# A change to a kernel

A Trainium2 kernel in Tile for eight cores. Each change is traced through the code before it is run; then its result is given, and at the end why.

## The inputs

From the reference program:

~~~python
D_MODEL = 1024
BATCH = 1
SEQ = 512
DEPTH = 2
GDN_HEADS = 8
GDN_HEAD_DIM = 128
GDN_WIDTH = GDN_HEADS * GDN_HEAD_DIM
CONV_K = 4
GDN_CHUNK = 64
DSA_HEADS = 8
DSA_HEAD_DIM = 128
DSA_WIDTH = DSA_HEADS * DSA_HEAD_DIM
IDX_HEADS = 8
IDX_HEAD_DIM = 64
TOPK_MAX = 256
DSA_QBLK = 64
ROPE_THETA = 10000.0
FF_DIM = -(-8 * D_MODEL // (3 * 256)) * 256
NORM_EPS = 1e-6
IN_SIZES = (
    3 * GDN_WIDTH,
    GDN_WIDTH,
    GDN_HEADS,
    GDN_HEADS,
    3 * DSA_WIDTH,
    IDX_HEADS * IDX_HEAD_DIM,
    IDX_HEAD_DIM,
    IDX_HEADS,
    D_MODEL,
    D_MODEL,
)
IN_COLS = 3 * GDN_WIDTH + GDN_WIDTH + 2 * GDN_HEADS + 3 * DSA_WIDTH + IDX_HEADS * IDX_HEAD_DIM + IDX_HEAD_DIM + IDX_HEADS + 2 * D_MODEL
kernel_name = "hybrid_gdn_dsa_gated_block"
_drawn_inputs = setup_float32
def setup_float32(seed: int = 0) -> dict:
    key = jax.random.key(0)
    ks = jax.random.split(key, 15)
    f32 = jnp.float32
    def normal(k, shape, scale):
        return jax.random.normal(k, shape, f32) * scale
    def gain(k, shape):
        return 1.0 + 0.02 * jax.random.normal(k, shape, f32)
    x = normal(ks[0], (BATCH, SEQ, D_MODEL), 1.0)
    norm_mix = gain(ks[1], (DEPTH, D_MODEL))
    w_in = normal(ks[2], (DEPTH, D_MODEL, IN_COLS), D_MODEL ** -0.5)
    conv_w = normal(ks[3], (DEPTH, CONV_K, 3 * GDN_WIDTH), CONV_K ** -0.5)
    a_log = jnp.log(jax.random.uniform(ks[4], (DEPTH, GDN_HEADS), f32, minval=1.0, maxval=16.0))
    dt = jnp.exp(jax.random.uniform(ks[5], (DEPTH, GDN_HEADS), f32, minval=math.log(1e-3), maxval=math.log(1e-1)))
    dt_bias = dt + jnp.log(-jnp.expm1(-dt))
    gdn_norm = gain(ks[6], (DEPTH, GDN_HEAD_DIM))
    w_out_gdn = normal(ks[7], (DEPTH, GDN_WIDTH, D_MODEL), GDN_WIDTH ** -0.5)
    w_out_dsa = normal(ks[8], (DEPTH, DSA_WIDTH, D_MODEL), DSA_WIDTH ** -0.5)
    w_o = normal(ks[9], (DEPTH, D_MODEL, D_MODEL), D_MODEL ** -0.5)
    norm_ffn = gain(ks[10], (DEPTH, D_MODEL))
    w_gate_up = normal(ks[11], (DEPTH, D_MODEL, 2 * FF_DIM), D_MODEL ** -0.5)
    w_down = normal(ks[12], (DEPTH, FF_DIM, D_MODEL), FF_DIM ** -0.5)
    norm_final = gain(ks[13], (D_MODEL,))
    return {"x": x, "norm_mix": norm_mix, "w_in": w_in, "conv_w": conv_w, "a_log": a_log,
            "dt_bias": dt_bias, "gdn_norm": gdn_norm, "w_out_gdn": w_out_gdn, "w_out_dsa": w_out_dsa,
            "w_o": w_o, "norm_ffn": norm_ffn, "w_gate_up": w_gate_up, "w_down": w_down,
            "norm_final": norm_final}
def setup_float32(seed=0):
    import zlib
    import numpy as np
    out = dict(_drawn_inputs(seed))
    spreads = {}
    factors = {'gdn_norm': 4.998, 'norm_final': 7.504, 'norm_ffn': 3.983}
    for name, (base, spread) in spreads.items():
        noise = np.random.default_rng([zlib.crc32(name.encode()), seed]).standard_normal(out[name].shape)
        drawn = base * np.exp(spread * noise) if base else spread * noise
        out[name] = __import__('jax').numpy.asarray(drawn.astype(out[name].dtype))
    for name, factor in factors.items():
        out[name] = (out[name] * factor).astype(out[name].dtype)
    return out
def setup_inputs():
    return {k: jnp.asarray(v).astype(jnp.bfloat16) for k, v in setup_float32(0).items()}
~~~

## The kernel

This version passes the check below. Parts that the changes do not touch are left out, as marked.

~~~python
import math
import numpy as np
import ml_dtypes
import concourse.bass as bass
from concourse import mybir
AF = mybir.ActivationFunctionType
ALU = mybir.AluOpType
BF = mybir.dt.bfloat16
F32 = mybir.dt.float32
G8 = [list(range(8))]
PSUM = bass.MemoryType.PSUM
NEG = -1e30
O_Z, O_A, O_QKVB, O_QI, O_KI, O_WI, O_GA, O_GB = 3072, 4096, 4112, 7184, 7696, 7760, 7768, 8792
# ... lines 14 to 19 left out
def _consts():
    bf = ml_dtypes.bfloat16
    c = {}
    ident = np.eye(128, dtype=np.float32)
    j = np.arange(128)
    triu = (j[:, None] <= j[None, :]).astype(np.float32)
    strict = np.where(j[:, None] < j[None, :], 0.0, NEG).astype(np.float32)
    incl = np.where(j[:, None] <= j[None, :], 0.0, NEG).astype(np.float32)
    lev = []
# ... lines 29 to 31 left out
    r128 = np.zeros((128, 128), np.float32)
    for m in range(64):
        r128[m + 64, m] = -1.0
        r128[m, m + 64] = 1.0
    r64 = np.zeros((128, 128), np.float32)
    for h in range(2):
        for m in range(32):
            r64[h * 64 + m + 32, h * 64 + m] = -1.0
            r64[h * 64 + m, h * 64 + m + 32] = 1.0
    sel0 = np.zeros((128, 128), np.float32)
    sel1 = np.zeros((128, 128), np.float32)
    for q in range(64):
# ... lines 44 to 50 stand in the diff
        swap[q, q + 64] = 1.0
        swap[q + 64, q] = 1.0
    dsel = np.zeros((128, 64), np.float32)
    for q in range(128):
        dsel[q, q % 64] = 1.0
    c["cf"] = np.concatenate([ident, np.ones((128, 128), np.float32), triu, swap, dsel], axis=1).astype(np.float32)
    def rope(dim):
        inv = (1.0 / (10000.0 ** (np.arange(0, dim, 2, dtype=np.float32) / dim))).astype(np.float32)
        ang = np.arange(512, dtype=np.float32)[:, None] * inv[None, :]
# ... lines 60 to 75 left out
def bcast(ap, n, at):
    sh = list(ap.shape)
    return ap.unsqueeze(at).broadcast_to(sh[:at] + [n] + sh[at:])
def kernel(tc, ins, outs):
# ... lines 80 to 83 left out
    V, S, P, T = nc.vector, nc.scalar, nc.gpsimd, nc.tensor
    C = _consts()
    dC = {k: nc.inline_tensor(v, name="c_" + k) for k, v in C.items()}
    pid = nc.sync.partition_id()
    pidv = nc.vector.partition_id()
    LN = "natural_log_exp_and_others"
    ET = mybir.EngineType
    SYNC = mybir.DependencyInfo(mybir.DependencyClass.Sync, mybir.DependencyReason.DATA)
    with ExitStack() as es:
        cp = es.enter_context(tc.sbuf_pool(name="const", bufs=1))
# ... lines 94 to 99 left out
        def psa(shape=(128, 512), dt=F32):
            return pa.tile(list(shape), dt, tag="a", name="psa")
        def psg(shape=(128, 512), dt=F32):
            return pg.tile(list(shape), dt, tag="g", name="psg")
        def psc(shape=(128, 8, 64), dt=F32):
            return pc.tile(list(shape), dt, tag="c", name="psc")
        last = [None]
        def mm(o, lhsT, rhs, **kw):
            last[0] = T.matmul(o, lhsT, rhs, **kw)
        def tr(o, i, idn):
            last[0] = T.transpose(o, i, idn)
        def dma(o, i, after=None):
            r = nc.sync.dma_start(out=o, in_=i)
            if after is not None:
                tc.add_manual_dep(r.ins, after.ins.name, SYNC, reason="pace")
            return r
        def exchange(dst, src, **kw):
            with tc.collective(replica_groups=G8, shared_outs=[dst], sems=1) as cc:
                (recv,) = cc.sems
                cc.remote_dma_broadcast_einops(dst, src, remote_sem=recv, **kw)
                cc.wait_inc(recv, 16, acquire=[dst])
        loads = deque()
        def pump(n, after=None):
            for _ in range(min(n, len(loads))):
                loads.popleft()(after if after is not None else last[0])
        fillers = deque()
        def fill(n):
            while n > 0 and fillers:
                try:
                    next(fillers[0])
                    n -= 1
                except StopIteration:
                    fillers.popleft()
        def drain(gen):
            for _ in gen:
                pass
        x_sb = ap.tile([64, 1024], BF, tag="t2k", name="x_sb", bufs=7)
        dma(x_sb[:], ins["x"][0])
# ... lines 138 to 157 stand in the diff
            q = []
            def t(name, shape):
                def mk():
                    if name not in w:
# ... lines 162 to 164 left out
            def add(tile, dst, src):
                def go(after):
                    dma(dst(tile()), src, after)
                q.append(go)
            qi = t("wqi", [128, 8, 648])
            a = t("wa", [128, 8, 4, 128])
            b = t("wb", [128, 8, 2, 128])
            vb = t("wvab", [128, 8, 130])
            ab = t("wab", [128, 8, 16])
# ... lines 174 to 191 stand in the diff
                src = ins[nm][l].rearrange("(k p) n -> p k n", p=128)
                for qq in range(4):
                    add(o, lambda x, qq=qq: x[:, 2 * qq:2 * qq + 2, :], src[:, 2 * qq:2 * qq + 2, :])
            gu = t("wgu", [128, 8, 2, FC])
            gsrc = ins["w_gate_up"][l].rearrange("(k p) n -> p k n", p=128)
            for s in range(2):
                for hh in range(2):
                    add(gu, lambda x, s=s, hh=hh: x[:, 4 * hh:4 * hh + 4, s, :], gsrc[:, 4 * hh:4 * hh + 4, bass.ds(pid * FC + s * FF, FC)])
            dn = t("wdn", [128, 3, 1024])
            for kt in range(3):
                n = min(128, FC - kt * 128)
                add(dn, lambda x, kt=kt, n=n: x[:n, kt, :], ins["w_down"][l, kt * 128:kt * 128 + n, :])
# ... lines 204 to 216 stand in the diff
        ropea = cp.tile([128, 4, 512], BF, name="ropea")
        hT = [cp.tile([128, 4, 64], F32, name="hT%d" % i) for i in range(2)]
        xps = psa((128, 8, 64), BF)
        for k in range(8):
            tr(xps[:, k, :], x_sb[:, k * 128:(k + 1) * 128], ident[0:64, 0:64])
        for hh in range(2):
# ... lines 223 to 230 stand in the diff
        hgn = cp.tile([128, 2], F32, name="hgn")
        eps1 = cp.tile([128, 1], F32, name="eps1")
        V.memset(eps1[:], EPS)
        eps4 = cp.tile([128, 1], F32, name="eps4")
        V.memset(eps4[:], 4 * EPS)
        nea = cp.tile([128, 2], F32, name="nea")
        dtb = cp.tile([128, 2], F32, name="dtb")
        cdiag = [None, None]
        Yn = [[cp.tile([128, 2, 128], BF, name="Yn%d%d" % (li, hh)) for hh in range(2)] for li in range(7)]
        def build_cdiag(l):
# ... lines 241 to 247 stand in the diff
                self.hg = ap.tile([128, 8, 64], F32, tag="t2k", name="nhg", bufs=7)
                self.ss = psc((128, 64))
            def half(self, i):
                sq = ap.tile([128, 4, 64], BF, tag="nsq", name="nsq", bufs=2)
                S.activation(sq[:], hT[i][:], AF.Square)
                V.tensor_tensor(self.hg[:, 4 * i:4 * i + 4, :], hT[i][:], bcast(self.gain[:, 4 * i:4 * i + 4], 64, 2), op=ALU.mult)
                for k in range(4):
                    mm(self.ss[:], ones, sq[:, k, :], start=(i == 0 and k == 0), stop=(i == 1 and k == 3))
# ... lines 256 to 266 left out
        for l in range(2):
# ... lines 268 to 271 left out
            exchange(hnE[:], hn[:], repeat="R p k f -> S p R k f")
            qips = psa((128, 4, 64))
            for p in range(4):
                for k in range(8):
                    mm(qips[:, p, :], w["wqi"][:, k, p * 128:(p + 1) * 128], hn[:, k, :], start=(k == 0), stop=(k == 7))
            wips = psg((128, 8))
            for k in range(8):
# ... lines 279 to 293 stand in the diff
                        P.memset(Yn[li][hh][:], 0.0)
            for i in range(2):
                V.tensor_copy(w["wvab"][:, :, 128 + i:129 + i], w["wab"][:, :, bass.ds(pidv + 8 * i, 1)])
            qib = mx_.tile([128, 4, 64], BF, tag="qib", name="qib")
            S.copy(qib[:], qips[:])
# ... lines 299 to 301 left out
            for hh in range(2):
# ... lines 303 to 306 left out
            qrps = psa((128, 4, 64))
            mm(qrps[:], r64, qib[:], start=True, stop=True)
            qt1 = mx_.tile([128, 4, 64], F32, tag="qt1", name="qt1")
            V.tensor_tensor(qt1[:], qips[:], bcast(ropeq[:, 0, :], 4, 1), op=ALU.mult)
            qt2 = mx_.tile([128, 4, 64], F32, tag="qt2", name="qt2")
            V.tensor_tensor(qt2[:], qrps[:], bcast(ropeq[:, 1, :], 4, 1), op=ALU.mult)
            qbd = mx_.tile([128, 4, 2, 64], BF, tag="qbd", name="qbd")
            V.memset(qbd[:], 0.0)
            for hh in range(2):
# ... lines 316 to 322 stand in the diff
            xc = mx_.tile([128, 3, 516], BF, tag="xc", name="xc")
            V.memset(xc[:, :, 0:4], 0.0)
            Vt = [mx_.tile([128, 2, 128], BF, tag="Vt%d" % hh, name="Vt") for hh in range(2)]
            Wt = [mx_.tile([128, 2, 128], BF, tag="Wt%d" % hh, name="Wt") for hh in range(2)]
            for hh in range(2):
                P.tensor_copy(Vt[hh][:], bcast(ident, 2, 1))
                P.tensor_copy(Wt[hh][:], bcast(ident, 2, 1))
            y = mx_.tile([128, 3, 512], BF, tag="y", name="y")
            zs = mx_.tile([128, 512], BF, tag="zs", name="zs")
            qg = mx_.tile([128, 3, 512], BF, tag="qg", name="qg")
            kv = ap.tile([128, 1024], BF, tag="t2k", name="kv", bufs=7)
# ... lines 334 to 336 left out
            def proj(wt):
                pr = psa()
                for k in range(8):
                    mm(pr[:], wt[:, k, :], hnE[:, :, k, :], start=(k == 0), stop=(k == 7))
                    if k % 2 == 1 and k < 7:
                        yield pr
                yield pr
            def p_a(s):
# ... lines 345 to 360 stand in the diff
                kib = mx_.tile([128, 512], BF, tag="t1k", name="kib", bufs=6)
                S.copy(kib[:], kips[:])
                kt1 = ap.tile([128, 512], F32, tag="t2k", name="kt1", bufs=7)
                V.tensor_tensor(kt1[:], kips[:], ropei[:, 0, :], op=ALU.mult)
                yield
                krps = psa()
                mm(krps[:], r64, kib[:], start=True, stop=True)
                kt2 = ap.tile([128, 512], F32, tag="t2k", name="kt2", bufs=7)
                V.tensor_tensor(kt2[:], krps[:], ropei[:, 1, :], op=ALU.mult)
                kiT = mx_.tile([128, 512], BF, tag="t1k", name="kiT", bufs=6)
                kiTs.append(kiT)
                V.tensor_tensor(kiT[:], kt1[:], kt2[:], op=ALU.add)
            def logits():
                for p in range(4):
                    lg = psa()
                    mm(lg[:], qbd[:, p].rearrange("p a b -> p (a b)"), kiTs[0][:], start=True, stop=True)
                    S.activation(rl[:, p, :], lg[:], AF.Relu)
                    yield
            def scores():
                scps = psa((128, 256))
                for hf in range(2):
                    for p in range(4):
                        mm(scps[64 * hf:64 * hf + 64, :], wd[:, p, :], rl[:, p, hf * 256:hf * 256 + 256], start=(p == 0), stop=(p == 3))
                    yield
                V.tensor_tensor(score[:], scps[:], cbias[:], op=ALU.add)
                dvef.append(topk())
            def rope_b(s, dst, ci):
                for bps in proj(w["wb"][:, :, s, :]):
                    yield
                bb = mx_.tile([128, 512], BF, tag="t1k", name="bb", bufs=6)
                S.copy(bb[:], bps[:])
                t1 = ap.tile([128, 512], F32, tag="t2k", name="bt1", bufs=7)
# ... lines 393 to 396 left out
                t2 = ap.tile([128, 512], F32, tag="t2k", name="bt2", bufs=7)
                V.tensor_tensor(t2[:], rps[:], ropea[:, ci + 1, :], op=ALU.mult)
                V.tensor_tensor(dst, t1[:], t2[:], op=ALU.add)
            def p_kb():
                yield from rope_b(1, kv[:, 0:512], 0)
                kvE_.append(ap.tile([128, 8, 1024], BF, tag="kvE", name="kvE"))
                exchange(kvE_[0][:], kv[:], repeat="R p f -> S p R f")
            def p_g():
# ... lines 405 to 422 stand in the diff
                wk = mx_.tile([128, 256], F32, tag="wk", name="wk")
                cur = score
                for r in range(16):
                    V.max(top[:, 8 * r:8 * r + 8], cur[:])
                    yield
# ... lines 428 to 436 left out
                V.tensor_reduce(thr[:], mx[:], axis=mybir.AxisListType.X, op=ALU.min)
                V.tensor_scalar(thr[:], thr[:], -1e29, None, op0=ALU.max)
                V.tensor_scalar(bias[:], score[:], thr[:], -1e38, op0=ALU.is_lt, op1=ALU.mult)
            def tk(n):
                while n > 0 and dvef:
                    try:
                        next(dvef[0])
                        n -= 1
# ... lines 445 to 452 stand in the diff
                vab.append(vp)
                for t in range(2):
# ... lines 455 to 467 stand in the diff
            S.activation(spa[:], spa[:], AF.Ln, bias=1.0)
# ... lines 469 to 522 stand in the diff
                S.activation(eu[:, sl], rk[:, sl], AF.Exp, bias=colk[:, c:c + 1])
# ... lines 524 to 565 stand in the diff
                for hh in range(2):
                    yp = psg((128, 2, 64))
                    yps.append(yp)
                    for c in range(2):
                        sl = slice((2 * hh + c) * 128, (2 * hh + c) * 128 + 128)
# ... lines 571 to 577 stand in the diff
                    for c in range(2):
                        wodd = cview(Wt[hh][:, c, :], b, 1)
                        mm(wps[:, c, :], ident, wodd, start=(c == 0), stop=False, skip_group_check=True)
                        mm(wps[:, c, :], Yn[li][hh][:, c, :], wodd, start=False, stop=True, skip_group_check=True)
                    if li < 6:
                        vp = psg((128, 2, 64))
                        for c in range(2):
                            mm(vp[:, c, :], Wt[hh][:, c, :], cview(Yn[li][hh][:, c, :], b, 0), start=True, stop=True)
                        vv = view(Vt[hh][:], b, 0)
                        V.tensor_tensor(vv, vv, vp[:].rearrange("p c (n b) -> p c n b", b=b), op=ALU.add)
# ... lines 588 to 633 stand in the diff
                vn = psg((128, 128))
                mm(vn[:], Wt[c // 2][:, c % 2, :], vt[:, c, :], start=True, stop=(c == 0))
                if c > 0:
                    mm(vn[:], nw[:, sl], St[:], start=False, stop=True)
                vnb = mx_.tile([128, 128], BF, tag="vnb", name="vnb", bufs=2)
# ... lines 639 to 646 stand in the diff
                    if c == 0:
                        V.tensor_copy(Sn[:], dps[:])
                    else:
                        V.scalar_tensor_tensor(Sn[:], St[:], gl[:, c:c + 1], dps[:], op0=ALU.mult, op1=ALU.add)
# ... lines 651 to 670 stand in the diff
            for m in range(8):
                for h in range(8):
# ... lines 673 to 679 stand in the diff
                ya = psa((128, 4, 64))
                s4 = slice(4 * hf, 4 * hf + 4)
# ... lines 682 to 688 stand in the diff
            nm_ = Norm(gffn[l], hf_[:])
            def wo(hf, hs_):
                for m in range(4):
                    for h in hs_:
# ... lines 693 to 707 stand in the diff
                loads.extend(W[1][1])
                pump(2)
                build_cdiag(1)
            act = fp.tile([128, 3, 512], BF, tag="act", name="act")
            for t in range(3):
                n = min(128, FC - t * 128)
                gp, up = psa(), psg()
# ... lines 715 to 719 left out
                fth = ap.tile([128, 512], F32, tag="t2k", name="fth", bufs=7)
                S.activation(fth[:n, :], gp[:n, :], AF.Tanh, scale=0.5)
                fg = ap.tile([128, 512], F32, tag="t2k", name="fg", bufs=7)
# ... lines 723 to 754 left out
        fo = ap.tile([64, 1024], BF, tag="t2k", name="fo", bufs=7)
# ... lines 756 to 760 left out
~~~

## The check

Each version is built for the chip and then run in the instruction-level simulator with its race detector on. The run must end, and the outputs must be finite and agree with the reference within bounds. A version can fail by a data race, a semaphore race, a deadlock, NaN or inf, wrong values, a read of memory that it has not written, or a refusal by the build. The simulator fills memory that was never written with NaN and refuses most reads of bytes that still belong to an earlier tile. Tile gives a tile its slot at its first write; tiles of one tag take their slots in the order in which the code first writes them, while other ready work may be reordered; a deadlock over slots is found when the kernel is built.

## Change 1, to the kernel above

~~~diff
--- before.py
+++ after.py
@@ -44,7 +44,7 @@
         for h in range(2):
             sel0[q, h * 64 + q] = 1.0
             sel1[64 + q, h * 64 + q] = 1.0
-    cb = np.concatenate([ident, np.ones((128, 128), np.float32), strict, incl] + lev + [r128, r64, sel0, sel1], axis=1)
+    cb = np.concatenate([ident, np.ones((128, 128), np.float32), r64, r128, strict, incl] + lev + [sel0, sel1], axis=1)
     c["cb"] = cb.astype(bf)
     swap = np.zeros((128, 128), np.float32)
     for q in range(64):
@@ -138,20 +138,18 @@
         cb = cp.tile([128, 15, 128], BF, name="cb")
         cbsrc = dC["cb"][:, :].rearrange("p (a b) -> p a b", b=128)
         dma(cb[:, 0:2, :], cbsrc[:, 0:2, :])
-        ident, ones, mstrict, mincl = cb[:, 0, :], cb[:, 1, :], cb[:, 2, :], cb[:, 3, :]
-        lev = [cb[:, 4 + i, :] for i in range(7)]
-        r128, r64, sel = cb[:, 11, :], cb[:, 12, :], [cb[:, 13, :], cb[:, 14, :]]
+        ident, ones, r64, r128 = cb[:, 0, :], cb[:, 1, :], cb[:, 2, :], cb[:, 3, :]
+        lev = [cb[:, 6 + i, :] for i in range(7)]
+        mstrict, mincl, sel = cb[:, 4, :], cb[:, 5, :], [cb[:, 13, :], cb[:, 14, :]]
         stage = cp.tile([128, 128], BF, name="stage")
         V.memset(stage[:], 0.0)
         dma(stage[0:16, :], ins["norm_mix"].rearrange("l (k p) -> (l k) p", p=128))
         dma(stage[16:32, :], ins["norm_ffn"].rearrange("l (k p) -> (l k) p", p=128))
         dma(stage[32:40, :], ins["norm_final"].rearrange("(k p) -> k p", p=128))
         dma(stage[40:42, :], ins["gdn_norm"][:, :])
-        for l in range(2):
-            for jj in range(4):
-                dma(stage[64 + 12 * l + 3 * jj:64 + 12 * l + 3 * jj + 3, :],
-                    ins["conv_w"][l, jj].rearrange("(s c) -> s c", s=3)[:, bass.ds(pid * 128, 128)])
-        dma(cb[:, 2:15, :], cbsrc[:, 2:15, :])
+        dma(cb[:, 2:6, :], cbsrc[:, 2:6, :])
+        stage2 = cp.tile([128, 128], BF, name="stage2")
+        V.memset(stage2[:], 0.0)
         def load_layer(l):
             w = {}
             win = ins["w_in"][l].rearrange("(k p) n -> p k n", p=128)
@@ -174,18 +172,19 @@
             g = t("wg", [128, 8, 2, 128])
             def qa(s):
                 add(a, lambda x: x[:, :, s, :], win[:, :, bass.ds(pid * 128 + s * 1024, 128)])
-            add(qi, lambda x: x[:, :, 0:576], win[:, :, O_QI:O_QI + 576])
+            qa(1)
+            add(qi, lambda x: x[:, :, 0:512], win[:, :, O_QI:O_QI + 512])
             add(qi, lambda x: x[:, :, 576:648], win[:, :, O_KI:O_KI + 72])
-            qa(1)
             add(ab, lambda x: x[:], win[:, :, O_A:O_A + 16])
+            add(vb, lambda x: x[:, :, 0:128], win[:, :, bass.ds(pid * 128 + O_QKVB + 2048, 128)])
             qa(0)
-            add(vb, lambda x: x[:, :, 0:128], win[:, :, bass.ds(pid * 128 + O_QKVB + 2048, 128)])
-            qa(2)
+            add(qi, lambda x: x[:, :, 512:576], win[:, :, O_KI:O_KI + 64])
             for s in (1, 0):
                 add(b, lambda x, s=s: x[:, :, s, :], win[:, :, bass.ds(pid * 128 + O_QKVB + s * 1024, 128)])
+            qa(2)
+            qa(3)
             for s in range(2):
                 add(g, lambda x, s=s: x[:, :, s, :], win[:, :, bass.ds(pid * 128 + O_GA + s * 1024, 128)])
-            qa(3)
             first = len(q)
             for nm in ("w_out_dsa", "w_out_gdn", "w_o"):
                 o = t(nm, [128, 8, 1024])
@@ -204,13 +203,10 @@
             return w, q, first
         W = [load_layer(0), load_layer(1)]
         loads.extend(W[0][1])
-        pump(1)
+        pump(2)
         ropeq = cp.tile([128, 2, 64], F32, name="ropeq")
-        dma(ropeq[:], dC["ropei"][:, :, bass.ds(pid * 64, 64)])
         cf = cp.tile([128, 4 * 128 + 64], F32, name="cf")
-        dma(cf[:], dC["cf"][:, :])
         identf, onesf, triuf, swapf, dself = (cf[:, 0:128], cf[:, 128:256], cf[:, 256:384], cf[:, 384:512], cf[:, 512:576])
-        pump(2)
         aldt = cp.tile([128, 2, 2], BF, name="aldt")
         ropei = cp.tile([128, 2, 512], F32, name="ropei")
         cbias = cp.tile([128, 256], F32, name="cbias")
@@ -223,8 +219,9 @@
             V.tensor_copy(hT[hh][:], xps[:, 4 * hh:4 * hh + 4, :])
         vps = psg((128, 128), BF)
         tr(vps[:], stage[:], ident)
-        vec = cp.tile([128, 128], F32, name="vec")
-        V.tensor_copy(vec[:], vps[:])
+        vec = cp.tile([128, 64], F32, name="vec")
+        V.tensor_copy(vec[:], vps[:, 0:64])
+        vec2 = cp.tile([128, 32], F32, name="vec2")
         gmix = [vec[:, 8 * l:8 * l + 8] for l in range(2)]
         gffn = [vec[:, 16 + 8 * l:24 + 8 * l] for l in range(2)]
         gfin = vec[:, 32:40]
@@ -241,7 +238,7 @@
             cdiag[l] = cp.tile([128, 3, 4, 128], BF, tag="cdiag", name="cdiag")
             for s in (1, 0, 2):
                 for jj in range(4):
-                    P.tensor_scalar(cdiag[l][:, s, jj, :], ident, vec[:, 64 + 12 * l + 3 * jj + s:65 + 12 * l + 3 * jj + s], None, op0=ALU.mult)
+                    P.tensor_scalar(cdiag[l][:, s, jj, :], ident, vec2[:, 12 * l + 3 * jj + s:12 * l + 3 * jj + s + 1], None, op0=ALU.mult)
         class Norm:
             def __init__(self, gain, dst):
                 self.gain, self.dst = gain, dst
@@ -279,15 +276,27 @@
                 for hh in range(2):
                     mm(wips[64 * hh:64 * hh + 64, :], hn[:, k, :], w["wqi"][:, k, 640:648], start=(k == 0), stop=(k == 7))
             if l == 0:
+                pump(3)
                 for i in range(2):
-                    dma(aldt[:, i, 0:1], ins["a_log"][i:i + 1, bass.ds(pid, 1)].broadcast_to([128, 1]), last[0])
+                    for jj in range(4):
+                        dma(stage2[12 * i + 3 * jj:12 * i + 3 * jj + 3, :],
+                            ins["conv_w"][i, jj].rearrange("(s c) -> s c", s=3)[:, bass.ds(pid * 128, 128)])
+                for i in range(2):
+                    dma(aldt[:, i, 0:1], ins["a_log"][i:i + 1, bass.ds(pid, 1)].broadcast_to([128, 1]))
                     dma(aldt[:, i, 1:2], ins["dt_bias"][i:i + 1, bass.ds(pid, 1)].broadcast_to([128, 1]))
+                dma(cf[:], dC["cf"][:, :])
+                pump(1)
+                dma(ropeq[:], dC["ropei"][:, :, bass.ds(pid * 64, 64)])
+                dma(cb[:, 6:15, :], cbsrc[:, 6:15, :])
                 pump(1)
                 dma(ropei[:], dC["ropei"][:, :, :])
                 dma(cbias[:], dC["cbias"].rearrange("c p n -> p c n")[:, bass.ds(pid, 1), :].rearrange("p c n -> p (c n)"))
-                pump(4)
+                pump(1)
                 dma(ropea[:], dC["ropea"][:, :, :])
-                pump(4)
+                pump(5)
+                vps2 = psg((128, 32), BF)
+                tr(vps2[:], stage2[0:32, :], ident[0:32, 0:32])
+                V.tensor_copy(vec2[:], vps2[:])
                 build_cdiag(0)
                 for li in range(7):
                     for hh in range(2):
@@ -316,7 +325,7 @@
                 sl = slice(64 * hh, 64 * hh + 64)
                 V.tensor_tensor(qbd[sl, :, hh, :], qt1[sl], qt2[sl], op=ALU.add)
             if l == 0:
-                V.tensor_scalar(hgn[:], vec[:, 40:42], 0.5, None, op0=ALU.mult)
+                V.tensor_copy(hgn[:], vec[:, 40:42])
                 S.activation(nea[:], aldt[:, :, 0], AF.Exp)
                 V.tensor_scalar(nea[:], nea[:], -1.0, None, op0=ALU.mult)
                 V.tensor_copy(dtb[:], aldt[:, :, 1])
@@ -345,16 +354,21 @@
                 for pr in proj(w["wa"][:, :, s, :]):
                     yield
                 S.copy(xc[:, s, 4:516], pr[:])
+            def sigm(pr):
+                th = ap.tile([128, 512], F32, tag="t2k", name="th", bufs=7)
+                S.activation(th[:], pr[:], AF.Exp, scale=-1.0)
+                S.activation(th[:], th[:], AF.Ln, bias=1.0)
+                return th
             def conv(s):
                 cps = psa()
                 for jj in range(4):
                     mm(cps[:], cdiag[l][:, s, jj, :], xc[:, s, 1 + jj:1 + jj + 512], start=(jj == 0), stop=(jj == 3))
                     if jj == 1:
                         yield
-                th = ap.tile([128, 512], F32, tag="t2k", name="th", bufs=7)
-                S.activation(th[:], cps[:], AF.Tanh, scale=0.5)
-                V.scalar_tensor_tensor(y[:, s, :], th[:], 1.0, cps[:], op0=ALU.add, op1=ALU.mult)
-                yield
+                th = sigm(cps)
+                S.activation(th[:], th[:], AF.Exp, scale=-1.0)
+                yield
+                V.tensor_tensor(y[:, s, :], th[:], cps[:], op=ALU.mult)
             def p_ki():
                 for kips in proj(w["wqi"][:, :, 512:640]):
                     yield
@@ -405,18 +419,22 @@
                 for s in range(2):
                     for gps in proj(w["wg"][:, :, s, :]):
                         yield
-                    S.activation(qg[:, 1 + s, :], gps[:], AF.Tanh, scale=0.5)
+                    th = sigm(gps)
+                    S.activation(qg[:, 1 + s, :], th[:], AF.Exp, scale=-1.0)
+                gR_.append(mx_.tile([128, 8, 2, 64], BF, tag="gR", name="gR"))
+                exchange(gR_[0][:], qg[:, 1:3, :].rearrange("p a (s f) -> p a s f", s=8), rearrange="R p a S f -> S p R a f")
             def p_qb():
                 yield from rope_b(0, qg[:, 0, :], 2)
-                qgR_.append(mx_.tile([128, 8, 3, 64], BF, tag="qgR", name="qgR"))
-                exchange(qgR_[0][:], qg[:].rearrange("p a (s f) -> p a s f", s=8), rearrange="R p a S f -> S p R a f")
+                qR_.append(mx_.tile([128, 8, 64], BF, tag="qR", name="qR"))
+                exchange(qR_[0][:], qg[:, 0, :].rearrange("p (s f) -> p s f", s=8), rearrange="R p S f -> S p R f")
             def p_z():
                 for zps in proj(w["wa"][:, :, 3, :]):
                     yield
-                zth = ap.tile([128, 512], F32, tag="t2k", name="zth", bufs=7)
-                S.activation(zth[:], zps[:], AF.Tanh, scale=0.5)
-                V.scalar_tensor_tensor(zs[:], zth[:], 1.0, zps[:], op0=ALU.add, op1=ALU.mult)
-            kvE_, qgR_, dvef = [], [], deque()
+                th = sigm(zps)
+                S.activation(th[:], th[:], AF.Exp, scale=-1.0)
+                yield
+                V.scalar_tensor_tensor(zs[:], th[:], hgn[:, l:l + 1], zps[:], op0=ALU.mult, op1=ALU.mult)
+            kvE_, qR_, gR_, dvef = [], [], [], deque()
             bias = mx_.tile([128, 256], BF, tag="bias", name="bias")
             def topk():
                 top = mx_.tile([128, 128], F32, tag="top", name="top")
@@ -445,8 +463,7 @@
                     except StopIteration:
                         dvef.popleft()
             drain(p_a(1))
-            drain(p_a(0))
-            drain(conv(1))
+            sp = mx_.tile([128, 2, 4], F32, tag="sp", name="sp")
             vab = []
             for tt in range(2):
                 vp = psg((128, 2, 130))
@@ -455,13 +472,9 @@
                     for k in range(8):
                         for i in range(2):
                             mm(vp[64 * i:64 * i + 64, t, :], hnE[:, 2 * (2 * tt + t) + i, k, :], w["wvab"][:, k, :], start=(k == 0), stop=(k == 7))
-                if tt == 0:
-                    drain(conv(0))
-            S.preload_act_table_set(LN)
-            sp = mx_.tile([128, 2, 4], F32, tag="sp", name="sp")
-            for tt in range(2):
-                V.tensor_scalar(sp[:, 0, 2 * tt:2 * tt + 2], vab[tt][:, :, 128], dtb[:, l:l + 1], None, op0=ALU.add)
-                V.tensor_scalar(sp[:, 1, 2 * tt:2 * tt + 2], vab[tt][:, :, 129], -1.0, None, op0=ALU.mult)
+                V.tensor_scalar(sp[:, 0, 2 * tt:2 * tt + 2], vp[:, :, 128], dtb[:, l:l + 1], None, op0=ALU.add)
+                V.tensor_scalar(sp[:, 1, 2 * tt:2 * tt + 2], vp[:, :, 129], -1.0, None, op0=ALU.mult)
+                S.copy(kv[:, 512 + 256 * tt:768 + 256 * tt].rearrange("p (a b) -> p a b", a=2), vp[:, :, 0:128])
             spa = mx_.tile([128, 2, 4], F32, tag="spa", name="spa")
             V.scalar_tensor_tensor(spa[:], sp[:], -1.0, sp[:], op0=ALU.mult, op1=ALU.max)
             S.activation(spa[:], spa[:], AF.Exp, scale=-1.0)
@@ -469,54 +482,44 @@
             V.scalar_tensor_tensor(sp[:], sp[:], 0.0, spa[:], op0=ALU.max, op1=ALU.add)
             g = mx_.tile([128, 4], F32, tag="g", name="g")
             V.tensor_scalar(g[:], sp[:, 0, :], nea[:, l:l + 1], None, op0=ALU.mult)
-            for tt in range(2):
-                S.copy(kv[:, 512 + 256 * tt:768 + 256 * tt].rearrange("p (a b) -> p a b", a=2), vab[tt][:, :, 0:128])
+            drain(conv(1))
             sq = ap.tile([128, 2, 512], BF, tag="t2k", name="gsq", bufs=7)
-            for s in (1, 0):
-                V.tensor_tensor(sq[:, s, :], y[:, s, :], y[:, s, :], op=ALU.mult)
+            V.tensor_tensor(sq[:, 1, :], y[:, 1, :], y[:, 1, :], op=ALU.mult)
+            drain(p_a(0))
             ki = p_ki()
-            for _ in range(4):
-                next(ki)
-            ssps = psg((128, 4, 4))
-            for s in range(2):
-                for c in range(4):
-                    mm(ssps[:, s, c:c + 1], sq[:, s, c * 128:(c + 1) * 128], ones[:, 0:1], start=True, stop=True)
-            mm(ssps[:, 2, :], triuf, g[:], start=True, stop=True)
-            mm(ssps[:, 3, :], onesf, g[:], start=True, stop=True)
+            next(ki)
+            ssps = psg((128, 3, 4))
+            mm(ssps[:, 1, :], triuf, g[:], start=True, stop=True)
+            mm(ssps[:, 2, :], onesf, g[:], start=True, stop=True)
+            gam = mx_.tile([128, 2, 4], F32, tag="gam", name="gam")
+            V.tensor_copy(gam[:], ssps[:, 1:3, :])
+            for c in range(4):
+                mm(ssps[:, 0, c:c + 1], sq[:, 1, c * 128:(c + 1) * 128], ones[:, 0:1], start=True, stop=True)
             kk = psg()
-            qk = psg()
             for c in range(4):
                 sl = slice(c * 128, c * 128 + 128)
                 mm(kk[:, sl], y[:, 1, sl], y[:, 1, sl], start=True, stop=True)
-                mm(qk[:, sl], y[:, 1, sl], y[:, 0, sl], start=True, stop=True)
-            next(ki)
             lnr = mx_.tile([128, 2, 4], F32, tag="lnr", name="lnr")
-            S.activation(lnr[:], ssps[:, 0:2, :], AF.Ln, bias=eps4[:])
-            gam = mx_.tile([128, 2, 4], F32, tag="gam", name="gam")
-            V.tensor_copy(gam[:], ssps[:, 2:4, :])
-            V.tensor_scalar(lnr[:], lnr[:], -0.5, None, op0=ALU.mult)
-            V.tensor_scalar(lnr[:, 0, :], lnr[:, 0, :], -0.5 * math.log(128.0), None, op0=ALU.add)
             lnk = lnr[:, 1, :]
+            S.activation(lnk, ssps[:, 0, :], AF.Ln, bias=eps1[:])
             rows = mx_.tile([128, 2, 4], F32, tag="rows", name="rows")
-            V.tensor_tensor(rows[:], lnr[:], bcast(gam[:, 0, :], 2, 1), op=ALU.add)
             colq = mx_.tile([128, 4], F32, tag="colq", name="colq")
-            V.tensor_tensor(colq[:], lnk, gam[:, 0, :], op=ALU.subtract)
             colk = mx_.tile([128, 4], F32, tag="colk", name="colk")
+            V.scalar_tensor_tensor(rows[:, 1, :], lnk, -0.5, gam[:, 0, :], op0=ALU.mult, op1=ALU.add)
+            V.scalar_tensor_tensor(colq[:], lnk, -0.5, gam[:, 0, :], op0=ALU.mult, op1=ALU.subtract)
             V.tensor_tensor(colk[:], colq[:], sp[:, 1, :], op=ALU.subtract)
+            cq = conv(0)
+            next(cq)
+            next(cq)
             rk = psc((128, 512))
-            rq = psc((128, 512))
             for c in range(4):
                 mm(rk[:, c * 128:(c + 1) * 128], rows[:, 1, c:c + 1].broadcast_to([128, 128]), identf, start=(c == 0), stop=False, skip_group_check=True)
             mm(rk[:], ident, bcast(mstrict, 4, 1), start=False, stop=True, skip_group_check=True)
-            for c in range(4):
-                mm(rq[:, c * 128:(c + 1) * 128], rows[:, 0, c:c + 1].broadcast_to([128, 128]), identf, start=(c == 0), stop=False, skip_group_check=True)
+            drain(cq)
             ke = mx_.tile([128, 2, 4], F32, tag="ke", name="ke")
             V.tensor_copy(ke[:, 0, :], rows[:, 1, :])
             V.tensor_tensor(ke[:, 1, :], colq[:], gam[:, 1, :], op=ALU.add)
-            drain(ki)
             eu = mx_.tile([128, 512], BF, tag="t1k", name="eu", bufs=6)
-            eq = mx_.tile([128, 512], BF, tag="t1k", name="eq", bufs=6)
-            qe = mx_.tile([128, 512], BF, tag="t1k", name="qe", bufs=6)
             U = mx_.tile([128, 512], BF, tag="U", name="U")
             for c in range(4):
                 sl = slice(c * 128, c * 128 + 128)
@@ -524,42 +527,69 @@
                 if c % 2 == 1:
                     s2 = slice(c * 128 - 128, c * 128 + 128)
                     V.tensor_tensor(U[:, s2], kk[:, s2], eu[:, s2], op=ALU.mult)
+            for _ in range(4):
+                next(ki)
             S.activation(ke[:], ke[:], AF.Exp)
-            S.activation(qe[:], rq[:], AF.Exp)
-            mm(rq[:], ident, bcast(mincl, 4, 1), start=False, stop=True, skip_group_check=True)
-            for c in range(4):
-                sl = slice(c * 128, c * 128 + 128)
-                S.activation(eq[:, sl], rq[:, sl], AF.Exp, bias=colq[:, c:c + 1])
             gl = mx_.tile([128, 4], F32, tag="gl", name="gl")
             S.activation(gl[:], gam[:, 1, :], AF.Exp)
             beta = mx_.tile([128, 4], F32, tag="beta", name="beta")
             S.activation(beta[:], sp[:, 1, :], AF.Exp, scale=-1.0)
             QK = mx_.tile([128, 512], BF, tag="QK", name="QK")
-            V.tensor_tensor(QK[:], qk[:], eq[:], op=ALU.mult)
             qd = mx_.tile([128, 512], BF, tag="qd", name="qd")
-            P.tensor_tensor(qd[:], y[:, 0, :], qe[:], op=ALU.mult)
             kE = mx_.tile([128, 4, 128], BF, tag="kE", name="kE")
             kD = mx_.tile([128, 4, 128], BF, tag="kD", name="kD")
             vt = mx_.tile([128, 4, 128], BF, tag="vt", name="vt")
+            def qbranch():
+                V.tensor_tensor(sq[:, 0, :], y[:, 0, :], y[:, 0, :], op=ALU.mult)
+                yield
+                sq_ps = psa((128, 4))
+                for c in range(4):
+                    mm(sq_ps[:, c:c + 1], sq[:, 0, c * 128:(c + 1) * 128], ones[:, 0:1], start=True, stop=True)
+                lnq = lnr[:, 0, :]
+                S.activation(lnq, sq_ps[:], AF.Ln, bias=eps1[:])
+                V.scalar_tensor_tensor(rows[:, 0, :], lnq, -0.5, gam[:, 0, :], op0=ALU.mult, op1=ALU.add)
+                V.tensor_scalar(rows[:, 0, :], rows[:, 0, :], -0.5 * math.log(128.0), None, op0=ALU.add)
+                yield
+                rq = psc((128, 512))
+                for c in range(4):
+                    mm(rq[:, c * 128:(c + 1) * 128], rows[:, 0, c:c + 1].broadcast_to([128, 128]), identf, start=(c == 0), stop=False, skip_group_check=True)
+                    if c == 1:
+                        yield
+                qe = mx_.tile([128, 512], BF, tag="t1k", name="qe", bufs=6)
+                S.activation(qe[:], rq[:], AF.Exp)
+                P.tensor_tensor(qd[:], y[:, 0, :], qe[:], op=ALU.mult)
+                yield
+                yield
+                mm(rq[:], ident, bcast(mincl, 4, 1), start=False, stop=True, skip_group_check=True)
+                qk = psa()
+                for c in range(4):
+                    sl = slice(c * 128, c * 128 + 128)
+                    mm(qk[:, sl], y[:, 1, sl], y[:, 0, sl], start=True, stop=True)
+                eq = mx_.tile([128, 512], BF, tag="t1k", name="eq", bufs=6)
+                for c in range(4):
+                    sl = slice(c * 128, c * 128 + 128)
+                    S.activation(eq[:, sl], rq[:, sl], AF.Exp, bias=colq[:, c:c + 1])
+                yield
+                V.tensor_tensor(QK[:], qk[:], eq[:], op=ALU.mult)
             def ktr():
                 ktp = psa((128, 4, 128), BF)
                 for c in range(4):
                     tr(ktp[:, c, :], y[:, 1, c * 128:c * 128 + 128], ident)
                 V.tensor_tensor(kE[:], ktp[:], bcast(ke[:, 0, :], 128, 2), op=ALU.mult)
-                V.tensor_tensor(kD[:], ktp[:], bcast(ke[:, 1, :], 128, 2), op=ALU.mult)
+                for c in range(4):
+                    S.activation(kD[:, c, :], ktp[:, c, :], AF.Copy, scale=ke[:, 1, c:c + 1])
                 yield
             def vtr():
                 vtp = psa((128, 4, 128), BF)
                 for c in range(4):
                     tr(vtp[:, c, :], y[:, 2, c * 128:c * 128 + 128], ident)
-                S.mul(vt[:], vtp[:], 0.5)
-                yield
-            fillers.extend([logits(), p_kb(), scores(), p_a(2), p_g(), conv(2), p_qb(), ktr(), p_z(), vtr()])
+                S.copy(vt[:], vtp[:])
+                yield
+            fillers.extend([ki, logits(), p_kb(), scores(), p_qb(), qbranch(), p_a(2), p_z(), conv(2), ktr(), p_g(), vtr()])
             def view(t_, b, odd):
                 return t_.rearrange("p c (n two b) -> p c n two b", two=2, b=b)[:, :, :, odd, :]
             def cview(t_, b, odd):
                 return t_.rearrange("p (n two b) -> p n two b", two=2, b=b)[:, :, odd, :]
-            fill(2)
             for li in range(7):
                 b = 1 << li
                 yps = []
@@ -571,7 +601,7 @@
                         mm(yp[:, c, :], U[:, sl], cview(Vt[hh][:, c, :], b, 0), start=True, stop=True)
                     V.tensor_tensor(view(Yn[li][hh][:], b, 0), yp[:].rearrange("p c (n b) -> p c n b", b=b),
                                     bcast(cview(lev[li], b, 0), 2, 1), op=ALU.mult)
-                    tk(1)
+                    tk(2)
                     fill(1)
                 for hh in range(2):
                     wps = psg((128, 2, 64))
@@ -588,46 +618,68 @@
                     S.copy(view(Wt[hh][:], b, 1), wps[:].rearrange("p c (n b) -> p c n b", b=b))
                     tk(2)
                     fill(2)
-                pump(2)
+                    pump(1)
             fill(1000)
-            S.preload_act_table_set(LN)
-            def attn(od):
-                for p in range(4):
-                    sps = psa()
-                    for hh in range(2):
-                        mm(sps[64 * hh:64 * hh + 64, :], qgR_[0][:, 2 * p + hh, 0, :], kvE_[0][:, 2 * p + hh, 0:512], start=True, stop=False, skip_group_check=True)
-                    for hf in range(2):
-                        mm(sps[:, hf * 256:hf * 256 + 256], sel[hf], bias[:], start=False, stop=True, skip_group_check=True)
-                    nmx = mx_.tile([128, 1], F32, tag="nmx", name="nmx", bufs=2)
-                    V.tensor_reduce(nmx[:], sps[:], axis=mybir.AxisListType.X, op=ALU.max, negate=True)
-                    pr = mx_.tile([128, 512], BF, tag="t1k", name="pr", bufs=6)
-                    rs = mx_.tile([128, 1], F32, tag="rs", name="rs", bufs=2)
-                    S.activation(pr[:], sps[:], AF.Exp, bias=nmx[:], accum_out=rs[:])
-                    V.reciprocal(rs[:], rs[:])
-                    V.tensor_scalar(pr[:], pr[:], rs[:], None, op0=ALU.mult)
+            tk(1000)
+            ops_ = psc((128, 512))
+            od = psc()
+            A = {}
+            def a_s(p):
+                sps = psa()
+                for hh in range(2):
+                    mm(sps[64 * hh:64 * hh + 64, :], qR_[0][:, 2 * p + hh, :], kvE_[0][:, 2 * p + hh, 0:512], start=True, stop=False, skip_group_check=True)
+                for hf in range(2):
+                    mm(sps[:, hf * 256:hf * 256 + 256], sel[hf], bias[:], start=False, stop=True, skip_group_check=True)
+                nmx = mx_.tile([128, 1], F32, tag="nmx", name="nmx", bufs=2)
+                V.tensor_reduce(nmx[:], sps[:], axis=mybir.AxisListType.X, op=ALU.max, negate=True)
+                pr = mx_.tile([128, 512], BF, tag="t1k", name="pr", bufs=6)
+                rs = mx_.tile([128, 1], F32, tag="rs", name="rs", bufs=2)
+                S.activation(pr[:], sps[:], AF.Exp, bias=nmx[:], accum_out=rs[:])
+                A[p] = (pr, rs)
+            def a_r(p):
+                pr, rs = A[p]
+                V.reciprocal(rs[:], rs[:])
+                V.tensor_scalar(pr[:], pr[:], rs[:], None, op0=ALU.mult)
+            def a_t(p):
+                pr, _ = A[p]
+                ptp = psa((128, 4, 128), BF)
+                for t in range(4):
+                    tr(ptp[:, t, :], pr[:, t * 128:(t + 1) * 128], ident)
+                pt = mx_.tile([128, 4, 128], BF, tag="t1k", name="pt", bufs=6)
+                S.copy(pt[:], ptp[:])
+                A[p] = pt
+            def a_p(p):
+                for hh in range(2):
+                    h = 2 * p + hh
+                    for t in range(4):
+                        mm(od[:, h, :], kvE_[0][:, h, 512 + t * 128:640 + t * 128], A[p][:, t, hh * 64:hh * 64 + 64], start=(t == 0), stop=(t == 3))
+            def attn():
+                for grp in ([(a_s, 0)], [(a_s, 1), (a_r, 0)], [(a_t, 0), (a_s, 2)], [(a_r, 1), (a_p, 0)], [(a_t, 1), (a_s, 3)],
+                            [(a_r, 2), (a_p, 1)], [(a_t, 2), (a_r, 3)], [(a_p, 2), (a_t, 3)], [(a_p, 3)]):
+                    for f, p in grp:
+                        f(p)
                     yield
-                    ptp = psa((128, 4, 128), BF)
-                    for t in range(4):
-                        tr(ptp[:, t, :], pr[:, t * 128:(t + 1) * 128], ident)
-                    pt = mx_.tile([128, 4, 128], BF, tag="t1k", name="pt", bufs=6)
-                    S.copy(pt[:], ptp[:])
-                    yield
-                    for hh in range(2):
-                        h = 2 * p + hh
-                        for t in range(4):
-                            mm(od[:, h, :], kvE_[0][:, h, 512 + t * 128:640 + t * 128], pt[:, t, hh * 64:hh * 64 + 64], start=(t == 0), stop=(t == 3))
-                    yield
-            ops_ = psc((128, 512))
+            fillers.append(attn())
             nw = mx_.tile([128, 512], BF, tag="nw", name="nw")
             for hh in range(2):
                 nwps = psg((128, 2, 128))
                 for c in range(2):
                     mm(nwps[:, c, :], kE[:, 2 * hh + c, :], Wt[hh][:, c, :], start=True, stop=True)
                 S.mul(nw[:, 256 * hh:256 * hh + 256], nwps[:].rearrange("p a b -> p (a b)"), -1.0)
-            tk(1000)
-            od = psc()
-            fillers.append(attn(od))
             osq = mx_.tile([128, 512], BF, tag="t1k", name="osq", bufs=6)
+            oz = ap.tile([128, 512], F32, tag="t2k", name="oz", bufs=7)
+            ob = mx_.tile([128, 512], BF, tag="ob", name="ob")
+            orr = ap.tile([128, 512], F32, tag="t2k", name="orr", bufs=7)
+            def onorm1(i):
+                s2 = slice(256 * i, 256 * i + 256)
+                V.tensor_tensor(oz[:, s2], ops_[:, s2], zs[:, s2], op=ALU.mult)
+                oss = psg((128, 256))
+                mm(oss[:], ones, osq[:, s2], start=True, stop=True)
+                S.activation(orr[:, s2], oss[:], AF.Ln, scale=1.0 / 128, bias=eps1[:])
+                S.activation(orr[:, s2], orr[:, s2], AF.Exp, scale=-0.5)
+            def onorm2(i):
+                s2 = slice(256 * i, 256 * i + 256)
+                V.tensor_tensor(ob[:, s2], oz[:, s2], orr[:, s2], op=ALU.mult)
             St = None
             for c in range(4):
                 sl = slice(c * 128, c * 128 + 128)
@@ -639,8 +691,8 @@
                 V.tensor_scalar(vnb[:], vn[:], beta[:, c:c + 1], None, op0=ALU.mult)
                 if c > 0:
                     mm(ops_[:, sl], St[:], qd[:, sl], start=False, stop=False, skip_group_check=True)
-                fill(1)
                 if c < 3:
+                    fill(1)
                     dps = psg((128, 128))
                     mm(dps[:], kD[:, c, :], vnb[:], start=True, stop=True)
                     Sn = mx_.tile([128, 128], BF, tag="Sn", name="Sn", bufs=2)
@@ -651,20 +703,18 @@
                     St = Sn
                 mm(ops_[:, sl], vnb[:], QK[:, sl], start=(c == 0), stop=True, skip_group_check=True)
                 S.activation(osq[:, sl], ops_[:, sl], AF.Square)
-                fill(1)
-            pump(3)
-            oss = psg()
-            mm(oss[:], ones, osq[:], start=True, stop=True)
-            orr = ap.tile([128, 512], F32, tag="t2k", name="orr", bufs=7)
-            S.activation(orr[:], oss[:], AF.Ln, scale=1.0 / 128, bias=eps1[:])
-            S.activation(orr[:], orr[:], AF.Exp, scale=-0.5)
-            on = ap.tile([128, 512], F32, tag="t2k", name="on", bufs=7)
-            V.tensor_tensor(on[:], ops_[:], orr[:], op=ALU.mult)
-            ob = mx_.tile([128, 512], BF, tag="ob", name="ob")
-            V.scalar_tensor_tensor(ob[:], on[:], hgn[:, l:l + 1], zs[:], op0=ALU.mult, op1=ALU.mult)
+                if c == 2:
+                    onorm1(0)
+                if c < 3:
+                    fill(1)
+            onorm2(0)
+            onorm1(1)
+            fill(1)
+            onorm2(1)
             oR = mx_.tile([128, 8, 64], BF, tag="oR", name="oR")
             exchange(oR[:], ob[:].rearrange("p (s f) -> p s f", s=8), rearrange="R p S f -> S p R f")
             fill(1000)
+            pump(2)
             oD = mx_.tile([128, 8, 64], BF, tag="oD", name="oD")
             V.tensor_copy(oD[:], od[:])
             yb = psc()
@@ -673,7 +723,7 @@
                     mm(yb[:, m, :], w["w_out_dsa"][:, h, m * 128:(m + 1) * 128], oD[:, h, :], start=(h == 0), stop=(h == 7))
             pump(2)
             mb = ap.tile([128, 8, 64], F32, tag="t2k", name="mb", bufs=7)
-            V.scalar_tensor_tensor(mb[:], qgR_[0][:, :, 2, :], 1.0, yb[:], op0=ALU.add, op1=ALU.mult)
+            V.tensor_tensor(mb[:], gR_[0][:, :, 1, :], yb[:], op=ALU.mult)
             ma = ap.tile([128, 8, 64], F32, tag="t2k", name="ma", bufs=7)
             mg = mx_.tile([128, 8, 64], BF, tag="mg", name="mg")
             for hf in range(2):
@@ -682,7 +732,7 @@
                 for m in range(4):
                     for h in range(8):
                         mm(ya[:, m, :], w["w_out_gdn"][:, h, (4 * hf + m) * 128:(4 * hf + m + 1) * 128], oR[:, h, :], start=(h == 0), stop=(h == 7))
-                V.scalar_tensor_tensor(ma[:, s4, :], qgR_[0][:, s4, 1, :], 1.0, ya[:], op0=ALU.add, op1=ALU.mult)
+                V.tensor_tensor(ma[:, s4, :], gR_[0][:, s4, 0, :], ya[:], op=ALU.mult)
                 V.tensor_tensor(mg[:, s4, :], ma[:, s4, :], mb[:, s4, :], op=ALU.add)
             hf_ = ap.tile([128, 8, 64], BF, tag="hn", name="hf")
             yo = [psa((128, 4, 64)) for _ in range(2)]
@@ -693,15 +743,16 @@
                         mm(yo[hf][:, m, :], w["w_o"][:, h, (4 * hf + m) * 128:(4 * hf + m + 1) * 128], mg[:, h, :], start=(m == 0 and h == 0), stop=(h == 7), skip_group_check=True)
             wo(0, range(4))
             wo(0, range(4, 8))
-            V.scalar_tensor_tensor(hT[0][:], yo[0][:], 0.5, hT[0][:], op0=ALU.mult, op1=ALU.add)
+            V.tensor_tensor(hT[0][:], yo[0][:], hT[0][:], op=ALU.add)
             wo(1, range(8))
             nm_.half(0)
-            V.scalar_tensor_tensor(hT[1][:], yo[1][:], 0.5, hT[1][:], op0=ALU.mult, op1=ALU.add)
+            V.tensor_tensor(hT[1][:], yo[1][:], hT[1][:], op=ALU.add)
             nm_.half(1)
             nm_.finish()
             mctx.__exit__(None, None, None)
             fctx = tc.sbuf_pool(name="ffn%d" % l, bufs=1, reuse_waits="tile")
             fp = fctx.__enter__()
+            S.preload_act_table_set("exp_and_others")
             hfE = ap.tile([128, 8, 8, 64], BF, tag="hnE", name="hfE")
             exchange(hfE[:], hf_[:], repeat="R p k f -> S p R k f")
             if l == 0:
~~~

### Trace

1. The diff, in order:
   - Constant `cb` is reordered: r64, r128 take slots 2 and 3, mstrict and mincl take 4 and 5, lev takes seven slots from 6, sel stays at 13 and 14.
   - The `cb` load splits into 0:2, 2:6 and, later, 6:15.
   - The conv weights move from `stage` to `stage2`, `vec2`.
   - The queue of weight loads in `load_layer` is reordered, and `wqi` now takes three loads instead of two.
   - The pumps before layer 0 go from `pump(1)` plus `pump(2)` to one `pump(2)`. The loads of `ropeq`, `cf` and the rest of `cb` move into `if l == 0`.
   - Tanh gates become `sigm` (Exp, Ln, Exp) in conv, z and the gates.
   - `qgR` splits into `qR` and `gR`.
   - The q branch of the decay work, the k transposes and the attention groups become generators in `fillers`.
   - Output normalization is done in halves, the factors of 0.5 go away, and an activation table preload is moved.

2. `cb` slots. The concatenation is ident 0, ones 1, r64 2, r128 3, strict 4, incl 5, lev 6 to 12, sel0 13, sel1 14. The new views read `cb[:, 2, :]` as r64, `6 + i` for i = 0..6 as 6 to 12, and 13 and 14 as sel. Fifteen slots agree. Slots 2:6 are loaded before layer 0. Slots 6:15 are loaded in the `if l == 0` block, ahead of `lev` in the inversion loop and `sel` in attention. These views have writers in time.

3. `stage2`. It is zeroed over 128 rows, then rows 12i+3jj .. +2 are loaded; the last is 12+9+2 = 23. `tr(vps2[:], stage2[0:32, :], ident[0:32, 0:32])` turns 32 rows by 128 into [128, 32], which is the tile's shape. `build_cdiag` indexes `12 * l + 3 * jj + s`, at most 23, and is called after the copy to `vec2`. The gains and `vec[:, 40:42]` stay inside the 64 columns kept in `vec`. That indexing holds.

4. The load queue. Before, it ran qi 0:576, qi 576:648, qa(1), ab, qa(0), vb, qa(2), b, b, g, g, qa(3): 12 entries. The old pumps were 1+2+1+4+4 = 12. So the first three, both `wqi` pieces among them, were issued before the layer loop.
   The new order is qa(1), qi 0:512, qi 576:648, ab, vb, qa(0), qi 512:576, b, b, qa(2), qa(3), g, g: 13 entries. The new pumps are 2+3+1+1+1+5 = 13. Totals agree, so the end of the block issues everything. What remains is whether each prefix covers the reads placed inside it.

5. First prefix. `loads.extend(W[0][1])` then `pump(2)` pops qa(1) and `add(qi, lambda x: x[:, :, 0:512], ...)`. The old second `pump(2)` after `cf` is deleted, and the printed lines up to the layer loop contain no other pump.
   In layer 0 the first reads are `w["wqi"][:, k, p * 128:(p + 1) * 128]`, columns 0:128 up to 384:512. They lie in the loaded 0:512, so `qips` is good.

6. Next read: `mm(wips[64 * hh:64 * hh + 64, :], hn[:, k, :], w["wqi"][:, k, 640:648], ...)`. Which load writes 640:648? Only `add(qi, lambda x: x[:, :, 576:648], win[:, :, O_KI:O_KI + 72])`, as 576+72 = 648 and the last eight columns are O_WI. That is queue entry three.
   It is issued by `pump(3)`, which stands after the `wips` loop, as the first line of `if l == 0`. At k = 0, hh = 0 the matmul is traced before that transfer exists. The same holds at k = 7.

7. Could Tile put the load first? Dependencies follow access history: the matmul sees a tile whose only earlier write covers 0:512, and the later load is a write after a read, so it is made to wait for the matmuls. In addition `pump` passes `last[0]`, which is then the last `wips` matmul, to `add_manual_dep` as a Sync edge: the load waits for the very read that needs it. No schedule repairs this. It is neither a race nor a cycle, because the load waits for the read and the read never waits for the load.

8. Could an unseen line issue it? Lines 256 to 266 and 268 to 271 are not printed, and a pump there cannot be excluded from the text alone. The old visible pumps sum to exactly the 12 entries before `first`, and the new ones to exactly 13, so the printed pumps account for the whole schedule. The verdict rests on them.
   The bytes at 576:648 of `wqi` for layer 0 have no earlier writer in the printed lines, so the 16 matmuls read never-written memory, NaN in the simulator.

9. Effect if it ran on: `wips` would be NaN and would feed the index weights `wd`, then `score`. The read comes first.

10. Remaining places. `wqi` 512:576 is used by `p_ki` through 512:640 only after all 13 entries are issued. `ropeq` and `r64` precede the rope of `qib`. `aldt` precedes the Exp for `nea`; `cf` precedes `triuf` and `identf`.

11. Values of the new gates. exp(-ln(1+exp(-x))) is the sigmoid. Doubled silu is gone, so eps4 becomes eps1 on the squared sums, `hgn` loses its 0.5 and `vt` its 0.5; the doubled gates are gone too, so the residual of `yo` loses its 0.5. The old output 0.5·(1+tanh) matches the new `gR` product. The projections are of order one, so exp(-x) does not overflow.

12. Generators. `proj` yields four times, and `p_ki` once more. One `next(ki)` plus four reaches that fifth yield; `ki` at the head of `fillers` then finishes before `logits` uses `kiTs[0]`. `qbranch` sets `QK` and `qd` before `fill(1000)` ends, ahead of their readers. `kD` by a Copy with a per-partition `scale` from SBUF and a PSUM input is allowed: the Trainium skill's ScalarE page gives scale as an immediate or a [128,1] operand. Slot counts for tags "a", "g", "c" are in lines left out, so a slot cycle cannot be tested.

13. Weighing. The arithmetic and the constant layout follow through. The certain fault on the printed lines is the `wips` read of `wqi` columns 640:648 in layer 0, met very early, with its only writer ordered after it. The forecast is a failure by a read of memory never written; NaN downstream is the second way it could show.

Verdict before the run: it reads memory that it has not written, or goes out of bounds (chance of passing: 8 in 100).

### Result

The version read memory that it had not written, or went out of bounds.

~~~text
concourse.bass_interp.WorkerFailure: Worker process crashed during simulation: 1 (exit code 1), 2 (exit code 1), 3 (exit code 1), 4 (exit code 1), 5 (exit code 1), 6 (exit code 1), 7 (exit code 1), 8 (exit code 1)
Worker 1 raised RuntimeError: Attempt to read data for sbuf tensor wqi_133 (id: 11) accessed memory that's uninitialized
(The other workers' errors are in this exception's `raised`, and on stderr.)
~~~

## Trying a fix

Step 6 found this fault. The message's `wqi_133` is the `wqi` tile whose columns 640:648 the `wips` matmuls read. With `qa(1)` first, `pump(2)` stops before the 576:648 entry. Both opening pieces must lead the queue, also for the `pump(2)` that starts `W[1][1]`.

~~~diff
--- before.py
+++ after.py
@@ -173,7 +173,7 @@
             def qa(s):
                 add(a, lambda x: x[:, :, s, :], win[:, :, bass.ds(pid * 128 + s * 1024, 128)])
-            qa(1)
             add(qi, lambda x: x[:, :, 0:512], win[:, :, O_QI:O_QI + 512])
             add(qi, lambda x: x[:, :, 576:648], win[:, :, O_KI:O_KI + 72])
+            qa(1)
             add(ab, lambda x: x[:], win[:, :, O_A:O_A + 16])
             add(vb, lambda x: x[:, :, 0:128], win[:, :, bass.ds(pid * 128 + O_QKVB + 2048, 128)])
~~~

The first two entries now write 0:512 and 576:648, all that `qips` and `wips` read, in both layers. `qa(1)` becomes entry three, issued by `pump(3)` before `p_a(1)`. The queue keeps 13 entries and no space is added. The remaining risk is a second fault hidden by the early stop: tile slots under the new generators, or pumps in left-out lines that layer 1 relies on. Chance of passing: 85 in 100.

The patched version read memory that it had not written, or went out of bounds.

~~~text
concourse.bass_interp.WorkerFailure: Worker process crashed during simulation: 1 (exit code 1), 2 (exit code 1), 3 (exit code 1), 4 (exit code 1), 5 (exit code 1), 6 (exit code 1), 7 (exit code 1), 8 (exit code 1)
Worker 1 raised RuntimeError: Attempt to read data for sbuf tensor wdn_2570 (id: 278) accessed memory that's potentially conflicting with
- wdn_1233 (line 160, id: 148)
(The other workers' errors are in this exception's `raised`, and on stderr.)
~~~

### A second try, on top of the first

The first fault is gone: `wips` is past, and another that it hid shows. `wdn_2570` is likely layer 1's `wdn`, read where bytes still belong to layer 0's `wdn_1233`: a piece was never issued. The queue grew from 12+12+4+3 = 31 entries to 32, since `wqi` takes three loads. Outside left-out lines, layer 0 used to pump 12+14+3+2 = 31; now it pumps 13+14+2+2 = 31. So the last `dn` entry stays behind and takes one of the two pops after `loads.extend(W[1][1])`, and layer 1 loses another pop at its own tail. The change cut `pump(3)` to `pump(2)`. Layer 1 needs that back plus slack for the extra entry; the pump after `fill(1000)` serves both layers, before `dn` is read.

~~~diff
--- before.py
+++ after.py
@@ -715,5 +715,5 @@
             exchange(oR[:], ob[:].rearrange("p (s f) -> p s f", s=8), rearrange="R p S f -> S p R f")
             fill(1000)
-            pump(2)
+            pump(5)
             oD = mx_.tile([128, 8, 64], BF, tag="oD", name="oD")
             V.tensor_copy(oD[:], od[:])
~~~

Layer 0 now pops 13+14+5 = 32, so the pops after the extend all go to layer 1, whose tail can take seven entries instead of four. Against the version before, layer 1 gains two pops for one added entry. An empty queue makes surplus pops harmless. The other entries keep their order and every earlier read passed. The risks are pumps in left-out lines, earlier slot waits for `wgu` and `wdn`, and values not yet compared. Chance of passing: 85 in 100.

The patched version passed the check.

The run confirms that both reads are now written first; the patched version was not run on a chip. It cures both faults and keeps the change. "must lead the queue" is too strong: `pump(3)` before the layer loop would also serve layer 0's `wips`. Nor does the `pump(2)` that starts `W[1][1]` show the need: by the printed counts, in the first patched run the `dn` entry left behind took one of its two pops, so it issued only 0:512 of layer 1's `wqi`, yet the run got past that layer's `wips` read; a left-out pump must have issued 576:648. Layer 1's shortfall depends on pumps in left-out lines, so the "slack" in `pump(5)` was a guess.

## Why change 1 failed

Two rules decide the case. The first comes from traced accesses: a load issued after a read cannot feed it, however the work is reordered, and `pump` also ties the load to `last[0]`. Before the change both `wqi` pieces stood first in the queue, and `pump(1)` plus `pump(2)` issued them before the reads.

The second comes from `pump`, which pops from one queue for the whole kernel: entries that layer 0 leaves behind take pops meant for layer 1, and every entry of a layer needs a pop ahead of its read. Before the change the printed pumps of layer 0 emptied its queue exactly, so `loads.extend(W[1][1])` started from an empty one. The change added an entry and took a pop from the tail of each layer.

A chip would be harmed too (not run): for the first fault the matmuls would use whatever bytes SBUF held, giving wrong index weights.

The trace in hindsight. Steps 5 to 7 decided the first fault: a prefix of two loads, the `wips` read of a column range in the third, and no schedule that repairs it. The trace missed the second. Step 4 compared only the 12 and 13 entries before `first`; the queue goes on with 12 loads of output weights, 4 of `wgu` and 3 of `wdn`, and the later pumps were never counted against them.

Step 8's "the printed pumps account for the whole schedule" is therefore false: in the version before the change, which passed, the printed lines pump 2+14+3+2 = 21 times for layer 1 against 31 entries, so left-out lines must pump too. Two items of step 1 are false, without weight for the verdict: the k transposes (`ktr`) and attention (`attn`) were already generators in `fillers`, and no preload is simply moved, since two `S.preload_act_table_set(LN)` calls are removed and one of `"exp_and_others"` is added.

Step 12 left the slot counts of tags "a", "g" and "c" untested because their pools are not printed; the patched version settles that they build.

To carry over. When a change reorders or lengthens a queue of loads that is issued in counted batches, recount which entries each batch pops, to the end of the queue and into the next layer, and compare them, column by column, with every read traced before the next batch.
